# A change to a kernel

A Trainium2 kernel in Tile. Each change is traced through the code before it is run; then its result is given, and at the end why.

## The inputs

From the reference program:

~~~python
D_MODEL = 1024
BATCH = 1
SEQ = 256
DEPTH = 2
N_MIXERS = 2
N_MLA_LAYERS = (DEPTH + 1) // 2
N_SB_LAYERS = DEPTH // 2
BLOCK_Q = 128
EPS = 1e-6
MLA_HEADS = 8
MLA_Q_LORA = 384
MLA_KV_LORA = 256
MLA_NOPE = 128
MLA_ROPE = 64
MLA_V = 128
ROPE_THETA = 10000.0
POS_OFFSET_MAX = 4096
SB_HEADS = 8
SB_HEAD_DIM = D_MODEL // SB_HEADS
MEM_LEN = 256
MEM_HEADS = 4
MEM_HEAD_DIM = 128
D_FF = 4 * D_MODEL
NEG_BIG = -1e30
N_A_LAYERS = DEPTH // 2
N_B_LAYERS = DEPTH - N_A_LAYERS
ALPHA = (2.0 * DEPTH) ** 0.25
BETA = (8.0 * DEPTH) ** -0.25
LN_EPS = 1e-5
NEG_INF = -1e30
RET_HEADS = 4
RET_QK_DIM = D_MODEL // RET_HEADS
RET_V_DIM = 2 * D_MODEL // RET_HEADS
RET_CHUNK = 128
RET_IN = 2 * RET_HEADS * RET_QK_DIM + 2 * RET_HEADS * RET_V_DIM
NSA_HEADS = 16
NSA_GROUPS = 4
NSA_REP = NSA_HEADS // NSA_GROUPS
NSA_HEAD_DIM = D_MODEL // NSA_HEADS
N_BRANCH = 3
CMP_STRIDE = 16
CMP_LEN = 2 * CMP_STRIDE
CMP_HIDDEN = 256
SLC_BLOCK = 64
SLC_TOPK = 16
WINDOW = 512
Q_BLOCK = 128
def setup_inputs(seed=0):
    out = dict(first_inputs(seed))
    for name, value in second_inputs(seed + 1).items():
        if name != "x":
            out[name + "_2"] = value
    return out
def setup_inputs(seed=0):
    import zlib
    import numpy as np
    out = dict(_drawn_inputs(seed))
    spreads = {}
    factors = {'norm_mix': 3.725,
     'norm_cross': 8.0,
     'norm_mem': 7.554,
     'mla_g_q': 8.0,
     'mla_g_kv': 5.909,
     'ada_b_2': 3.32,
     'kv_ada_b_2': 29.213,
     'cmp_pe_2': 8.0,
     'cmp_b1_2': 62.566}
    for name, (base, spread) in spreads.items():
        noise = np.random.default_rng([zlib.crc32(name.encode()), seed]).standard_normal(out[name].shape)
        drawn = base * np.exp(spread * noise) if base else spread * noise
        out[name] = jnp.asarray(drawn.astype(out[name].dtype))
    for name, factor in factors.items():
        out[name] = (out[name] * factor).astype(out[name].dtype)
    return out
~~~

## The kernel

This version passes the check below. Parts that the changes do not touch are left out, as marked.

~~~python
import math
from contextlib import ExitStack
import numpy as np
import concourse.bass as bass
from concourse import mybir
F32 = mybir.dt.float32
F32R = mybir.dt.float32r
F16 = mybir.dt.float16
I32 = mybir.dt.int32
U32 = mybir.dt.uint32
AF = mybir.ActivationFunctionType
ALU = mybir.AluOpType
AX = mybir.AxisListType
PSUM = bass.MemoryType.PSUM
P = 128
S = 256
D = 1024
KT = D // P
# ... lines 19 to 21 left out
ALPHA = 4.0 ** 0.25
# ... lines 23 to 27 left out
PART = 64
GROUP = 4
EARLY = 32
# ... lines 31 to 80 left out
    cols, arrs, at = {}, [], 0
# ... lines 82 to 84 left out
        arrs.append(np.asarray(a, dtype=f))
    return np.ascontiguousarray(np.concatenate(arrs, axis=1)), cols
def _ret_tables():
# ... lines 88 to 90 left out
    ang = np.arange(S, dtype=f)[:, None] * theta[None, :]
# ... lines 92 to 102 left out
        dec.append(np.concatenate(full, axis=1))
    return np.ascontiguousarray(np.concatenate([cos, sin] + dec, axis=1).astype(f))
VEC = {}
# ... lines 106 to 123 left out
    at = 0
    for n, v in parts:
        VEC[n] = (at, at + v.shape[1])
        at += v.shape[1]
    return np.ascontiguousarray(np.concatenate([v for _, v in parts], axis=1))
def pack(a):
# ... lines 130 to 132 left out
    o["pos"] = np.ascontiguousarray(np.broadcast_to(a["positions"], (P, S)))
    o["crow"] = np.ascontiguousarray(np.broadcast_to(a["c_2"], (P, D)))
    o["vec"] = _vectors(a)
# ... lines 136 to 144 left out
    for h in range(H_MLA):
        b = h * (P + ROPE)
        r = b + P
        blocks.append(_tiles(uq, [slice(b, b + P),
                                  np.concatenate([np.arange(r, r + ROPE), np.arange(r + half, r + ROPE),
                                                  np.arange(r, r + half)])]))
        blocks.append(_tiles(ukv, [slice(h * 2 * P, h * 2 * P + P)]))
# ... lines 152 to 156 left out
    o["sb_qk"] = _pack_t(wq, [slice(s * D + h * P, s * D + (h + 1) * P) for h in range(8) for s in range(2)])
    o["sb_v"] = _pack_v(wq[:, 2 * D:])
    o["sb_o"] = _pack_t(a["sb_w_o"][0], group=GROUP)
    for i in range(2):
        o[f"xa_q{i}"] = _pack_t(a["xa_w_q"][i])
        o[f"xa_k{i}"] = _pack_t(a["xa_w_kv"][i][:, :512], group=GROUP)
# ... lines 163 to 167 left out
    o["ret_v"] = _pack_v(wr[:, 2 * D:4 * D])
    o["ret_qk"] = _pack_t(wr, [slice(s * D + h * 256 + j * P, s * D + h * 256 + (j + 1) * P)
                               for h in range(RET_H) for s in range(2) for j in range(2)])
    o["ret_g"] = _pack_t(wr[:, 4 * D:])
# ... lines 172 to 180 left out
    gate = np.concatenate([wi[:, D:], np.zeros((D, P - 48), wi.dtype)], axis=1)
# ... lines 182 to 188 left out
    for i in range(2):
# ... lines 190 to 193 left out
        o[f"peer_u{i}"] = np.ascontiguousarray(u.transpose(1, 3, 2, 0).reshape(NK, P, D))
        o[f"peer_v{i}"] = np.ascontiguousarray(a["peer_v_2"][i].reshape(NK, NK, D))
    ada = np.concatenate([a["ada_w_2"][0].T, a["ada_w_2"][1].T, a["kv_ada_w_2"].T], axis=0)
    o["ada"] = np.ascontiguousarray(ada.reshape(112, P, D))
    return o
class Stream:
    def __init__(self, k, plan):
        self.k = k
        self.grans = [g for _, gs in plan for g in gs]
        self.names = [name for name, gs in plan for _ in gs]
        self.raw = {}
# ... lines 205 to 208 left out
        self.at = 0
        self.col = 0
    def start(self):
        while self.next_dma < min(RAW_BUFS, len(self.grans)):
# ... lines 213 to 216 left out
        raw = self.k.stream.tile([P, 1024], F32, name="raw", bufs=RAW_BUFS)
        self.k.nc.sync.dma_start(raw, self.grans[g])
        self.raw[g] = raw
        self.next_dma += 1
    def _conv(self):
        g = self.next_conv
        k = self.k
        raw = self.raw.pop(g)
# ... lines 225 to 234 left out
        self.rests.append(rest)
# ... lines 236 to 239 left out
    def ahead(self):
        self.rest()
        while self.next_conv < min(self.at + AHEAD, len(self.grans)):
# ... lines 243 to 245 left out
    def block(self, name, cols):
        if self.col + cols > 1024:
            self.skip()
        if self.col == 0:
            self.conv.pop(self.at - 1, None)
            self.k.tick()
            self.ahead()
            self.k.run_posts()
# ... lines 254 to 265 left out
class TileSum:
    def __init__(self, k, ps, n, start=True):
        self.k, self.ps, self.n, self.start = k, ps, n, start
    def square(self, i, src):
        sq = self.k.act.tile([P, S], F32, name="sq", bufs=2)
        self.k.nc.scalar.activation(sq, src, AF.Square)
        self.add(i, sq)
    def add(self, i, x):
        k = self.k
        mm = k.nc.tensor.matmul
        if i == 0:
            self.acc = x
        elif i < self.n - 1:
            prev = self.acc
            if i == 1:
                self.acc = k.act.tile([P, S], F32, name="acc", bufs=2)
# ... lines 282 to 288 stand in the diff
    def __init__(self, tc, aps, ctx):
        self.tc, self.nc, self.a, self.ctx = tc, tc.nc, aps, ctx
        self.defer = []
        self.posts = []
        self.bg = []
        self.pool_share = 4
    def tick(self):
        for g in list(self.bg):
            try:
                next(g)
            except StopIteration:
                self.bg.remove(g)
    def drain_bg(self):
        while self.bg:
            self.tick()
    def logexp(self):
        self.nc.scalar.preload_act_table_set("natural_log_exp_and_others")
    def post(self, f):
        self.posts.append(f)
    def run_posts(self):
        p, self.posts = self.posts, []
        for f in p:
            f()
    def later(self, f, tiles=1):
        self.defer.append([tiles, f])
    def due(self, cap=3):
        for d in self.defer:
            d[0] -= 1
        run = [d for d in self.defer if d[0] <= 0][:cap]
        self.defer = [d for d in self.defer if d not in run]
        return [f for _, f in run]
    def flush(self):
        d, self.defer = self.defer, []
        for _, f in d:
            f()
    def c(self, name):
        a, b = self.ccols[name]
        return self.const[:, a:b]
    def v(self, name, i):
        a, b = VEC[name]
        assert a + i < b
        return self.vec[:, a + i:a + i + 1]
    def mm3(self, ps, wh, wl, xh, xl, start, stop):
        mm = self.nc.tensor.matmul
# ... lines 333 to 339 stand in the diff
            banks.append(t)
        mm = self.nc.tensor.matmul
        done = 0
        if self.ws.at == 0:
# ... lines 344 to 349 stand in the diff
                done += 1
                if self.ws.at == 0 and done == 2:
                    self.ws._conv()
                    self.ws.rest()
            self.run_posts()
            for n in range(GROUP):
                wh, wl = self.ws.block(name, P)
                o = banks[n // 2][:, n % 2, :]
                kw = dict(skip_group_check=True)
# ... lines 359 to 365 stand in the diff
        self.run_posts()
        for n in range(first, nt):
            ps = (psum or self.ps).tile([P, S], F32, name=tag)
            d = self.due()
            for i in range(kt):
                wh, wl = self.ws.block(name, P)
                self.mm3(ps, wh, wl, xh[:, i, :], xl[:, i, :], i == 0, i == kt - 1)
            for f in d:
                f()
            evac(n, ps)
    def lin_v(self, name, xh, xl, kt, cg, evac):
        mm = self.nc.tensor.matmul
        self.run_posts()
        for g in range(cg):
            pt = []
            for b in range(2):
                ps = self.ps.tile([P, 512], F32, name="lin")
                pt.append(ps)
            d = self.due()
            for i in range(kt):
                wh, wl = self.ws.block(name, 512)
                for b in range(2):
                    t = slice(b * P, (b + 1) * P)
                    mm(pt[b], xh[:, i, t], wh, start=i == 0, stop=False)
                    mm(pt[b], xl[:, i, t], wh, start=False, stop=False)
                    mm(pt[b], xh[:, i, t], wl, start=False, stop=i == kt - 1)
            for f in d:
                f()
            for b in range(2):
                evac(g, b, pt[b])
    def split(self, h, l, src, scale=None):
        vec = self.nc.vector
        self.run_posts()
        if scale is None:
            self.nc.scalar.activation(h, src, AF.Copy)
            self.post(lambda: vec.tensor_tensor(l, src, h.bitcast(F32), op=ALU.subtract))
        else:
            self.nc.scalar.activation(h, src, AF.Copy, scale=scale)
            self.post(lambda: vec.scalar_tensor_tensor(l, src, scale, h.bitcast(F32), op0=ALU.mult, op1=ALU.subtract))
    def rstd(self, ps, n, eps, pool, name, width=S, out=None):
        nc = self.nc
        v = pool.tile([P, width], F32, name="meanc", bufs=1)
        nc.vector.tensor_scalar(v, ps, 1.0 / n, eps, op0=ALU.mult, op1=ALU.add)
        return self.rstd_of(v, pool, name, width, out)
    def rstd_of(self, v, pool, name, width=S, out=None):
        nc = self.nc
        y = pool.tile([P, width], F32, name="modt", bufs=2)
        t = pool.tile([P, width], F32, name="modt", bufs=2)
# ... lines 414 to 420 left out
    def setup(self):
        nc, ctx, tc = self.nc, self.ctx, self.tc
        cp = ctx.enter_context(tc.tile_pool(name="const", bufs=1))
        self.cp = cp
        self.stream = ctx.enter_context(tc.tile_pool(name="stream", bufs=1))
        self.xp = ctx.enter_context(tc.tile_pool(name="xres", bufs=1))
        arr, self.ccols = _consts()
        self.const = cp.tile([P, arr.shape[1]], F32, name="consts")
        self.vec = cp.tile([P, self.a["vec"].shape[1]], F32, name="vecs")
        self.X = self.xp.tile([P, KT, S], F32, name="X")
        self.mod = cp.tile([P, 112], F32, name="mod")
        self.ident = self.c("ident")
        self.ones = cp.tile([P, P], F32, name="onesm")
        nc.vector.memset(self.ones, 1.0)
    def early_load(self, u):
        x = lambda c0, c1: self.nc.sync.dma_start(self.X[:, c0:c1, :], self.a["xT"][:, c0:c1, :])
        if u == 0:
            self.nc.sync.dma_start(self.vec, self.a["vec"])
            x(0, 2)
        elif u == 1:
# ... lines 441 to 447 stand in the diff
        nc, cp = self.nc, self.cp
        self.iota8 = cp.tile([P, P, 8], F16, name="iota8")
        nc.vector.tensor_copy(self.iota8, self.c("iota").unsqueeze(2).to_broadcast([P, P, 8]))
    def open_ps(self):
# ... lines 452 to 473 stand in the diff
        c2 = float(np.float32(round(rest * 2 ** 21) / 2 ** 21))
# ... lines 475 to 495 stand in the diff
        for j in range(112 + 2):
            if j < 112:
                t = pool.tile([P, D], F32, name="adaw", bufs=3)
                nc.sync.dma_start(t, self.a["ada"][j])
                tiles[j] = t
            if j >= 2:
                t = tiles.pop(j - 2)
                nc.vector.tensor_tensor_reduce(out=t, in0=t, in1=crow, scale=1.0, scalar=0.0,
                                               op0=ALU.mult, op1=ALU.add, accum_out=self.mod[:, j - 2:j - 1])
            yield
            if j % 4:
                yield
        a, b = VEC["ada_b"][0], VEC["kv_ada_b"][1]
        nc.vector.tensor_tensor(self.mod, self.mod, self.vec[:, a:b], op=ALU.add)
        for c0 in (8, 32, 48 + 8, 48 + 32, 96 + 8):
            nc.vector.tensor_scalar(self.mod[:, c0:c0 + 8], self.mod[:, c0:c0 + 8], 1.0, None, op0=ALU.add)
    def norm_begin(self, gname, gi, kts=KT, tag="x", pool=None, bank="sum"):
        st = {}
        pool = pool or self.act
        st["h"] = pool.tile([P, kts, S], F32R, name=tag + "h", bufs=1)
        st["l"] = pool.tile([P, kts, S], F32R, name=tag + "l", bufs=1)
        st["ps"] = self.ps.tile([P, S], F32, name=bank, bufs={"sum": 1, "o": 1, "s": 2}[bank])
        st["g"], st["gi"], st["kts"] = gname, gi, kts
        st["sum"] = TileSum(self, st["ps"], kts)
        return st
# ... lines 521 to 528 stand in the diff
        def evac(n, ps):
            x = self.X[:, n, :]
            if scale is None:
                nc.vector.tensor_tensor(x, ps, x, op=ALU.add)
            else:
                t = self.act.tile([P, S], F32, name="modt", bufs=2)
                nc.vector.tensor_tensor(t, ps, scale, op=ALU.mult)
                nc.vector.tensor_tensor(x, t, x, op=ALU.add)
            if nxt is not None:
                self.norm_tile(nxt, n, x)
# ... lines 539 to 549 stand in the diff
        nc = self.nc
        s = pool.tile([P, 384], F32, name="ss", bufs=sb)
        mx = pool.tile([P, 2], F32, name="mx", bufs=5)
        sm = pool.tile([P, 2], F32, name="sm", bufs=5)
# ... lines 554 to 579 left out
    def out_bank(self):
        self.run_posts()
# ... lines 582 to 584 left out
        mm = self.nc.tensor.matmul
# ... lines 586 to 589 left out
    class Pipe:
        def __init__(self, steps, lag):
            self.steps, self.lag, self.q = steps, list(lag) + [0], []
        def push(self, h):
            self.q.append([h, 0, None, 0])
            self.run()
        def run(self):
# ... lines 597 to 605 left out
        def drain(self):
            while self.q:
                self.run()
        def pre(self, every, head=lambda e: e):
            def f(i):
                if i % every == 0:
                    self.run()
                while any(head(e[0]) <= i for e in self.q):
                    self.run()
            return f
        def gen(self):
            while self.q:
                self.run()
                yield
    def mla(self):
# ... lines 621 to 627 stand in the diff
            krot = mp.tile([P, S], F32, name="krot")
            kpe = mp.tile([P, S], F32, name="kpe")
# ... lines 630 to 635 stand in the diff
                    self.norm_tile(cq, n, p)
                elif n < 5:
                    self.norm_tile(ckv, n - 3, p)
                    if n == 4:
                        rr["x"] = rs()
# ... lines 641 to 647 stand in the diff
                    r2 = self.act.tile([P, S], F32, name="mean", bufs=1)
                    nc.vector.tensor_mul(r2, r, r)
                    v = mp.tile([P, 2, S], F32, name="vqk")
                    for j, (st, m) in enumerate(((cq, QL), (ckv, KVL))):
                        nc.vector.scalar_tensor_tensor(v[:, j, :], st["ps"], 1.0 / m, r2, op0=ALU.mult, op1=ALU.mult)
# ... lines 653 to 656 left out
                        nc.vector.tensor_mul(rr[key], rr[key], r)
                    nc.vector.tensor_tensor(rqcs, rr["q"], self.cs, op=ALU.mult)
                    nc.vector.tensor_tensor(kpe, kpe, self.cs, op=ALU.mult)
# ... lines 660 to 668 stand in the diff
                if g == 0 and b == 0:
                    pk = self.ps.tile([P, S], F32, name="o", bufs=1)
                    nc.tensor.matmul(pk, self.c("dup"), kpe, start=True, stop=True)
# ... lines 672 to 675 left out
                nc.scalar.activation(V[:, b, g * 512:(g + 1) * 512], p, AF.Copy, scale=rkcol[:, b:b + 1])
            self.mem_k(0, lat_norms)
            self.iota_table()
            self.bg.append(self.ada_gen())
# ... lines 680 to 682 left out
            oh = mp.tile([P, KT, S], F32R, name="oh")
            ol = mp.tile([P, KT, S], F32R, name="ol")
# ... lines 685 to 694 left out
            def out(h, pT):
                c = slice(h * P, (h + 1) * P)
                o = self.pv(pT, V[:, 0, c], V[:, 1, c])
                self.split(oh[:, h, :], ol[:, h, :], o)
            pipe = self.Pipe([lambda h, _: scores(*h), lambda h, s: self.soft_norm(*s), lambda h, s: tr(h, s),
                              lambda h, t: out(h[0], t)], (1, 1, 1))
            for h in range(H_MLA):
                dst = []
                for j in range(3):
                    t = mp.tile([P, S], F32, name=f"qk{j}", bufs=2)
                    dst.append(t)
                def evac_q(n, p):
                    nc.vector.tensor_tensor(dst[n], p, (rq, rqcs)[n], op=ALU.mult)
                def evac_k(n, p):
                    nc.vector.tensor_tensor(dst[2], p, rr["k"], op=ALU.mult)
                self.lin_t("mla_heads", cq["h"], cq["l"], 3, 2, evac_q)
                self.lin_t("mla_heads", ckv["h"], ckv["l"], 2, 1, evac_k)
                self.later(lambda h=h, dst=dst: pipe.push((h, dst)), 2)
            self.flush()
            self.bg.append(pipe.gen())
            self.mem_v(0)
            pipe.drain()
            self.nxt = self.norm_begin("norm_cross", 0)
            self.resid("mla_o", oh, ol, KT, self.nxt)
    def mem_load(self):
        self.memn = self.mempool.tile([P, KT, S], F32, name="memn")
        self.nc.sync.dma_start(self.memn, self.a["memT"])
    def mem_k(self, i, hook=None):
        nc = self.nc
        mp = self.mempool
        mk = self.memkv.tile([P, 4, S], F32, name="memk", bufs=2)
        if i == 0:
            st = self.norm_begin("norm_mem", 0, pool=mp, tag="m", bank="s")
            self.mk, self.mst, self.mem_r = [mk], [st], None
        else:
            st = {"h": mp.tile([P, KT, S], F32R, name="mh", bufs=1), "l": mp.tile([P, KT, S], F32R, name="ml", bufs=1)}
            self.mk.append(mk)
            self.mst.append(st)
# ... lines 733 to 745 stand in the diff
        for n in range(4):
            nc.gpsimd.tensor_tensor(mk[:, n, :], mk[:, n, :], self.mem_r, op=ALU.mult)
    def cols(self, r, dst):
# ... lines 749 to 751 left out
        self.nc.vector.tensor_copy(dst, pt.rearrange("p (j k) -> p j k", k=P)[:, :2, 0])
# ... lines 753 to 758 left out
    def cross(self, i):
        nc, tc = self.nc, self.tc
        st = self.nxt
        rs = self.late(st, D, "rs")
        mm = nc.tensor.matmul
        scale = P ** -0.5
        with tc.tile_pool(name="cross", bufs=1, reuse_waits="tile") as mp:
            oh = mp.tile([P, 4, S], F32R, name="coh")
            ol = mp.tile([P, 4, S], F32R, name="col")
# ... lines 768 to 794 left out
            def out(h, pT):
                o = self.out_bank()
                for m in range(2):
                    mm(o, self.mv[i][:, m, h * P:(h + 1) * P], pT[:, m * S:(m + 1) * S], start=m == 0, stop=m == 1)
                self.split(oh[:, h, :], ol[:, h, :], o)
            pipe = self.Pipe([lambda h, _: scores(*h), lambda h, s: norm(*s), lambda h, s: tr(h, s),
                              lambda h, t: out(h[0], t)], (1, 1, 1))
            def evac(n, p):
                q = mp.tile([P, S], F32, name="q", bufs=2)
                nc.vector.tensor_tensor(q, p, rs(), op=ALU.mult)
                self.later(lambda: pipe.push((n, q)))
            self.lin_t(f"xa_q{i}", st["h"], st["l"], KT, 4, evac)
            self.flush()
            if i == 0:
                self.bg.append(pipe.gen())
                self.mem_k(1)
                self.mem_v(1)
                pipe.drain()
            self.nxt = self.norm_begin("norm_mlp", i * KT)
            self.resid(f"xa_o{i}", oh, ol, 4, self.nxt, pre=pipe.pre(1, lambda e: e[0]))
    def mlp(self, i):
        nc, tc = self.nc, self.tc
        st = self.nxt
        rs = self.late(st, D, "rs")
        with tc.tile_pool(name="mlp", bufs=1, reuse_waits="tile") as mp:
            yh = mp.tile([P, 32, S], F32R, name="yh")
            yl = mp.tile([P, 32, S], F32R, name="yl")
            def evac(n, p):
# ... lines 823 to 828 left out
                if n == 1:
                    rs()
            self.lin_t(f"mlp_in{i}", st["h"], st["l"], KT, 32, evac)
            r2 = mp.tile([P, S], F32, name="r2")
            nc.vector.tensor_mul(r2, rs(), rs())
            if i == 0:
                self.nxt = self.norm_begin("norm_mix", KT)
            else:
                self.nxt = self.norm_begin("norm_final", 0)
            self.resid(f"mlp_out{i}", yh, yl, 32, self.nxt, scale=r2)
    def sb(self):
        nc, tc = self.nc, self.tc
        st = self.nxt
        rs = self.late(st, D, "rs")
        mm = nc.tensor.matmul
        scale = P ** -0.5
        with tc.tile_pool(name="sb", bufs=1, reuse_waits="tile") as mp:
            V = mp.tile([P, 2, D], F32, name="V")
            rcol = mp.tile([P, 2], F32, name="rcol")
            box = {}
            def evac_v(g, b, p):
                if "r" not in box:
                    box["r"] = rs()
                    self.cols(box["r"], rcol)
                nc.scalar.activation(V[:, b, g * 512:(g + 1) * 512], p, AF.Copy, scale=rcol[:, b:b + 1])
            self.lin_v("sb_v", st["h"], st["l"], KT, 2, evac_v)
            oh = mp.tile([P, KT, S], F32R, name="oh")
            ol = mp.tile([P, KT, S], F32R, name="ol")
# ... lines 857 to 873 left out
            def sums(h, zs):
# ... lines 875 to 878 left out
                mm(p[:, P:256], self.ones, sp[:, 256:384], start=False, stop=True)
# ... lines 880 to 887 left out
                return z
            def out(h, a):
                c = slice(h * P, (h + 1) * P)
# ... lines 891 to 897 stand in the diff
                    t = mp.tile([P, S], F32, name=f"qk{j}", bufs=2)
# ... lines 899 to 909 stand in the diff
        t = self.act.tile([P, S], F32, name="modt", bufs=2)
        (eng or self.nc.vector).tensor_scalar(t, src, self.modcol(sc, n), self.modcol(sh, n), op0=ALU.mult, op1=ALU.add)
        self.split(h, l, t)
    def final(self):
        nc = self.nc
# ... lines 915 to 925 stand in the diff
            self.nc.gpsimd.tensor_scalar(x, x, ALPHA, None, op0=ALU.mult)
    def ret(self):
        nc, tc = self.nc, self.tc
        mm = nc.tensor.matmul
        xh, xl = self.h1
        with tc.tile_pool(name="ret", bufs=1, reuse_waits="tile") as mp:
# ... lines 932 to 934 left out
            V = mp.tile([P, 2, 2048], F32, name="V")
            on = mp.tile([P, 16, S], F32, name="on")
            yh = mp.tile([P, 16, S], F32R, name="yh")
            yl = mp.tile([P, 16, S], F32R, name="yl")
            def evac_v(g, b, p):
                m = mp.tile([P, 1], F32, name="vm", bufs=4)
                v = V[:, b, g * 512:(g + 1) * 512]
# ... lines 942 to 944 left out
            self.lin_v("ret_v", xh, xl, KT, 4, evac_v)
# ... lines 946 to 955 left out
            def out(h, a):
                pss = self.ps.tile([P, S], F32, name="sum", bufs=1)
                for d in range(4):
                    c = slice(h * 512 + d * P, h * 512 + (d + 1) * P)
                    o = self.pv(a, V[:, 0, c], V[:, 1, c])
                    sq = self.act.tile([P, S], F32, name="sq", bufs=2)
                    nc.scalar.activation(sq, o, AF.Square)
                    nc.vector.tensor_copy(on[:, h * 4 + d, :], o)
                    mm(pss, self.ones, sq, start=d == 0, stop=d == 3)
                return pss
            def norm(h, pss):
                r = self.rstd(pss, RET_DV, LN_EPS, self.act, "rs")
# ... lines 968 to 970 left out
            pipe = self.Pipe([lambda h, _: scores(*h), lambda h, s: out(h[0], s), lambda h, t: norm(h[0], t)], (1, 1))
            for h in range(RET_H):
# ... lines 973 to 975 left out
                def evac(n, p):
# ... lines 977 to 979 left out
                    dst = (q, k)[n // 2]
# ... lines 981 to 983 left out
                    nc.vector.tensor_mul(dst[:, 0, :], x1, cos)
                    nc.gpsimd.tensor_mul(t1, x2, sin)
                    nc.vector.tensor_tensor(dst[:, 0, :], dst[:, 0, :], t1, op=ALU.subtract)
                    nc.vector.tensor_mul(dst[:, 1, :], x1, sin)
                    nc.gpsimd.tensor_mul(t2, x2, cos)
                    nc.vector.tensor_tensor(dst[:, 1, :], dst[:, 1, :], t2, op=ALU.add)
                self.lin_t("ret_qk", xh, xl, KT, 4, evac)
                self.later(lambda h=h, q=q, k=k: pipe.push((h, (q, k))))
            def evac_g(n, p):
# ... lines 993 to 995 left out
                self.split(yh[:, n, :], yl[:, n, :], sg)
                if pipe.q:
                    self.later(pipe.run)
            self.lin_t("ret_g", xh, xl, KT, 16, evac_g)
            self.flush()
            pipe.drain()
            self.logexp()
# ... lines 1003 to 1010 stand in the diff
            b = self.vec[:, b0 + c * KT:b0 + (c + 1) * KT]
            nc.vector.tensor_tensor(t[:, 2 * j, :], g, self.mod[:, sc:sc + KT], op=ALU.mult)
            nc.vector.tensor_tensor(t[:, 2 * j + 1, :], b, self.mod[:, sc:sc + KT], op=ALU.mult)
            nc.vector.tensor_tensor(t[:, 2 * j + 1, :], t[:, 2 * j + 1, :], self.mod[:, sh:sh + KT], op=ALU.add)
            self.lnab[sc, sh] = t[:, 2 * j, :], t[:, 2 * j + 1, :]
        ab = self.cp.tile([P, 2, 3 * KT], F32, name="lnx")
        for i, c0 in enumerate((g0, b0)):
            nc.vector.tensor_scalar(ab[:, i, :], self.vec[:, c0:c0 + 3 * KT], ALPHA, None, op0=ALU.mult)
# ... lines 1019 to 1028 left out
    def ln_stats(self):
        nc = self.nc
        self.flush()
        mean = self.act.tile([P, S], F32, name="mean", bufs=1)
        m2 = self.act.tile([P, S], F32, name="meanc", bufs=1)
        nc.vector.tensor_scalar(mean, self.ln_ps[:, 0, :], 1.0 / D, None, op0=ALU.mult)
        for n in range(KT):
            nc.gpsimd.tensor_tensor(self.X[:, n, :], self.X[:, n, :], mean, op=ALU.subtract)
        nc.vector.tensor_tensor(m2, mean, mean, op=ALU.mult)
        nc.vector.scalar_tensor_tensor(m2, self.ln_ps[:, 1, :], 1.0 / D, m2, op0=ALU.mult, op1=ALU.subtract)
        nc.vector.tensor_scalar(m2, m2, 0.0, LN_EPS, op0=ALU.max, op1=ALU.add)
        self.ln_r = self.rstd_of(m2, self.act, "rs")
    def ln_resid(self, name, yh, yl, kt, layer, which):
        ps = self.ps.tile([P, 2, S], F32, name="sum", bufs=1)
        self.ln_begin(ps)
        self.lin_t(name, yh, yl, kt, KT, lambda n, p: self.ln_in(n, p, layer, which))
        self.ln_stats()
    def ln_tile(self, n):
        x = self.X[:, n, :]
        self.nc.vector.tensor_tensor(x, x, self.ln_r, op=ALU.mult)
    def ln_map(self, n, h, l, ab):
        nc = self.nc
        a, b = (v[:, n:n + 1] for v in ab)
        x = self.X[:, n, :]
        t = self.act.tile([P, S], F32, name="modt", bufs=2)
        nc.scalar.activation(h[:, n, :], x, AF.Identity, scale=a, bias=b)
        nc.vector.tensor_scalar(t, x, a, b, op0=ALU.mult, op1=ALU.add)
        nc.vector.tensor_tensor(l[:, n, :], t, h[:, n, :].bitcast(F32), op=ALU.subtract)
# ... lines 1057 to 1060 left out
    def ln_store(self, c, store):
        nc = self.nc
        for n in range(KT):
            x = self.X[:, n, :]
            self.ln_tile(n)
# ... lines 1066 to 1071 left out
    def peer(self, layer):
        nc, tc = self.nc, self.tc
        mm = nc.tensor.matmul
        es = ExitStack()
        hh = self.act.tile([P, KT, S], F32R, name="xh", bufs=1)
        hl = self.act.tile([P, KT, S], F32R, name="xl", bufs=1)
        for n in range(KT):
            self.ln_tile(n)
            self.ln_map(n, hh, hl, self.lnab[layer * 48 + 32, layer * 48 + 24])
# ... lines 1081 to 1093 left out
        tp = tk.enter_context(tc.tile_pool(name="topk", bufs=1, reuse_waits="tile"))
        pe = tk.enter_context(tc.tile_pool(name="pe", bufs=2, space=PSUM, reuse_waits="tile"))
        keys = tp.tile([P, 16, NK], F32, name="keys")
        nc.scalar.dma_start(keys, self.a[f"peer_k{layer}"])
        sv, si = [], []
        for b in range(2):
            t = tp.tile([P, 16, TOPK], F32, name=f"sv{b}")
            sv.append(t)
            t = tp.tile([P, 16, TOPK], U32, name=f"si{b}")
            si.append(t)
        work = []
        def top16(vals, idx, src):
            nc.vector.max(vals[:, 0:8], src)
            nc.vector.max_index(idx[:, 0:8], vals[:, 0:8], src)
            nc.vector.match_replace(src, vals[:, 0:8], src, -3e38)
            nc.vector.max(vals[:, 8:16], src)
            nc.vector.max_index(idx[:, 8:16], vals[:, 8:16], src)
        spt = {}
        def evac_q(n, p):
            q = tp.tile([P, S], F32, name="q", bufs=2)
            nc.scalar.copy(q, p)
            def score():
# ... lines 1116 to 1122 left out
                if n % 4 == 3:
                    for b in range(2):
                        s = tp.tile([P, 4, NK], F32, name=f"sc{b}", bufs=3)
                        nc.scalar.copy(s.rearrange("p a b -> p (a b)"), spt[b])
                        for j in range(4):
                            work.append(lambda b=b, j=j, s=s: top16(sv[b][:, n - 3 + j, :], si[b][:, n - 3 + j, :],
                                                                    s[:, j, :]))
            self.later(score)
        def tile2(shape, dt, name):
            r = []
            for b in range(2):
                t = tp.tile(shape, dt, name=f"{name}{b}", bufs=1)
                r.append(t)
            return r
        def route():
            done = 0
            while done < 32:
# ... lines 1140 to 1143 left out
                yield
# ... lines 1145 to 1153 left out
            yield
            yield
            for b in range(2):
                for h in range(8):
                    top16(cv[b][:, h, :], ci[b][:, h, :], comb[b][:, h, :, :].rearrange("p a b -> p (a b)"))
                    yield
            ix = []
            for j in range(2):
                ix.append(tile2([P, P], F32, f"ix{j}"))
# ... lines 1163 to 1218 left out
        def u_chunks(c0, c1, dst, per=None):
# ... lines 1220 to 1267 left out
        ab = es.enter_context(tc.tile_pool(name="ab", bufs=1, reuse_waits="tile"))
# ... lines 1269 to 1313 left out
        ps = pw.tile([P, 2, S], F32, name="w")
# ... lines 1315 to 1319 left out
    def nsa(self):
        nc, tc = self.nc, self.tc
        mm = nc.tensor.matmul
        with ExitStack() as es:
# ... lines 1324 to 1326 left out
            h1 = self.act.tile([P, KT, S], F32R, name="xh", bufs=1), self.act.tile([P, KT, S], F32R, name="xl", bufs=1)
# ... lines 1328 to 1358 left out
            def zbuild(c, p, swapped):
                for e in range(2):
                    for par in range(2):
                        src = nat[:, c * 2 + p, :] if e == par else swapped
# ... lines 1363 to 1366 left out
            def evac_k(n, p):
# ... lines 1368 to 1385 left out
            pg = self.ps.tile([P, 2, 256], F32, name="lin")
# ... lines 1387 to 1413 left out
            oh = mp.tile([P, KT, S], F32R, name="kh")
            ol = mp.tile([P, KT, S], F32R, name="kl")
# ... lines 1416 to 1450 left out
            acc = {}
# ... lines 1452 to 1489 left out
            pipe = self.Pipe([s0, sn, s1, s2], (2, 1, 2))
# ... lines 1491 to 1501 left out
            pipe.drain()
            self.ln_resid("nsa_o", oh, ol, KT, 1, 0)
def plan_of(stages, a):
# ... lines 1505 to 1510 left out
    def peer(i):
        u, v = f"peer_u{i}", f"peer_v{i}"
        late = PART - EARLY
# ... lines 1514 to 1529 left out
def body(tc, aps, out, stages=STAGES):
    nc = tc.nc
    with ExitStack() as ctx:
# ... lines 1533 to 1542 left out
        if "mla" in stages:
            k.mempool = mem.enter_context(tc.tile_pool(name="mem", bufs=1))
# ... lines 1545 to 1549 left out
        for s in stages:
# ... lines 1551 to 1569 left out
            elif s == "ret":
                if s == stages[0]:
# ... lines 1572 to 1574 left out
                    k.h1 = (k.act.tile([P, KT, S], F32R, name="xh", bufs=1),
                            k.act.tile([P, KT, S], F32R, name="xl", bufs=1))
# ... lines 1577 to 1613 left out
~~~

## The check

Each version is built for the chip and then run in the instruction-level simulator with its race detector on. The run must end, and the outputs must be finite and agree with the reference within bounds. A version can fail by a data race, a semaphore race, a deadlock, NaN or inf, wrong values, a read of memory that it has not written, or a refusal by the build. The simulator fills memory that was never written with NaN and refuses most reads of bytes that still belong to an earlier tile. Tile gives a tile its slot at its first write; tiles of one tag take their slots in the order in which the code first writes them, while other ready work may be reordered; a deadlock over slots is found when the kernel is built. The race detector takes semaphore waits and drains, with what follows from them, as order. Queue order serves between TensorE's matmuls and transposes, except in the row-tile case below; on another engine it does not order a compute instruction's write after an earlier compute instruction's read, whatever the distance. It also counts as data races, when nothing orders them, two engines on one PSUM bank and 32-partition quadrant, reads included; two matmuls from different row tiles of one tiling mode into one bank and quadrant; and two Pool instructions in which different Q7 cores both read or both write the same 16 partitions, the cores being counted from each operand's start partition. A wait on an engine's compute instruction covers its earlier compute instructions. Most reads of SBUF or PSUM bytes last written under another tensor's name are refused, padding included.

## Change 1, to the kernel above

~~~diff
--- before.py
+++ after.py
@@ -282,7 +282,7 @@
             k.nc.gpsimd.tensor_tensor(self.acc, prev, x, op=ALU.add)
         if i == self.n - 2:
             acc = self.acc
-            k.later(lambda: mm(self.ps, k.ones, acc, start=self.start, stop=False, skip_group_check=True))
+            k.later(lambda: mm(self.ps, k.ones, acc, start=self.start, stop=False, skip_group_check=True), 2)
         if i == self.n - 1:
             k.later(lambda: mm(self.ps, k.ones, x, start=False, stop=True, skip_group_check=True))
 class Kern:
@@ -333,7 +333,7 @@
         mm(ps, wh, xh, start=start, stop=False)
         mm(ps, wh, xl, start=False, stop=False)
         mm(ps, wl, xh, start=False, stop=stop)
-    def lin_head(self, name, xh, xl, kt, evac, psum, tag, pre=None, look=5):
+    def lin_head(self, name, xh, xl, kt, evac, psum, tag, pre=None, look=5, hook=None):
         banks = []
         for j in range(GROUP // 2):
             t = psum.tile([P, 2, S], F32, name=tag)
@@ -344,6 +344,7 @@
             self.ws._conv()
             self.ws.rest()
         for i in range(kt):
+            d = self.due(2)
             self.run_posts()
             while pre and done < min(i + look, kt):
                 pre(done)
@@ -359,7 +360,10 @@
                 mm(o, wh, xh[:, i, :], start=i == 0 and n % 2 == 0, stop=False, **kw)
                 mm(o, wh, xl[:, i, :], start=False, stop=False, **kw)
                 mm(o, wl, xh[:, i, :], start=False, stop=i == kt - 1, **kw)
-        self.flush()
+            for f in d:
+                f()
+            if hook:
+                hook(i)
         for n in range(GROUP):
             evac(n, banks[n // 2][:, n % 2, :])
     def lin_t(self, name, xh, xl, kt, nt, evac, psum=None, tag="lin", first=0):
@@ -441,7 +445,6 @@
             x(2, 4)
             x(4, 6)
             x(6, 8)
-            self.rope_load()
         elif u == 3:
             self.nc.sync.dma_start(self.const, self.a["consts"])
     def iota_table(self):
@@ -452,22 +455,20 @@
         es = ExitStack()
         self.ps = es.enter_context(self.tc.tile_pool(name="ps", bufs=3, space=PSUM, reuse_waits="tile"))
         return es
-    def rope_load(self):
-        if not hasattr(self, "mempool"):
-            return
+    def rope_table(self, room):
+        nc = self.nc
         self.cs = self.mempool.tile([P, S], F32, name="cs")
-        self.pos = self.act.tile([P, S], I32, name="modt", bufs=2)
-        self.nc.sync.dma_start(self.pos, self.a["pos"])
-    def rope_table(self):
-        nc, tp = self.nc, self.act
-        pi = self.pos
-        ang = tp.tile([P, S], F32, name="mean", bufs=1)
-        t = tp.tile([P, S], F32, name="meanc", bufs=1)
         inv, ph, pht = (self.v("rope", i) for i in range(3))
-        nc.vector.tensor_copy(ang, pi)
+        ang, t = room[:, 0:S], room[:, S:2 * S]
+        pos = room[:, 2 * S:3 * S].bitcast(I32)
+        nc.sync.dma_start(pos, self.a["pos"])
+        yield
+        nc.vector.tensor_copy(ang, pos)
         nc.vector.tensor_scalar(ang, ang, inv, None, op0=ALU.mult)
+        yield
         nc.vector.tensor_scalar(t, ang, 1.0 / TWO_PI, pht, op0=ALU.mult, op1=ALU.add)
         nc.vector.tensor_scalar(t, t, 12582912.0, None, op0=ALU.add)
+        yield
         nc.vector.tensor_scalar(t, t, -12582912.0, None, op0=ALU.add)
         c1 = 6.28125
         rest = TWO_PI - c1
@@ -475,21 +476,28 @@
         c3 = rest - c2
         for cst in (c1, c2, c3):
             nc.vector.scalar_tensor_tensor(ang, t, -cst, ang, op0=ALU.mult, op1=ALU.add)
+            yield
         nc.vector.tensor_scalar(ang, ang, ph, None, op0=ALU.add)
         nc.vector.tensor_scalar(ang, ang, 3.1415925, -3.1415925, op0=ALU.min, op1=ALU.max)
+        yield
         nc.scalar.activation(self.cs, ang, AF.Sin)
+        self.logexp()
     def silu_c(self):
         nc = self.nc
         self.crow = self.adap.tile([P, D], F32, name="crow", bufs=1)
         e = self.adap.tile([P, D], F32, name="adaw", bufs=3)
         nc.sync.dma_start(self.crow, self.a["crow"])
+        yield
+        yield
         nc.scalar.activation(e, self.crow, AF.Exp, scale=-1.0)
+        yield
         nc.scalar.activation(e, e, AF.Ln, bias=1.0)
+        yield
         nc.scalar.activation(e, e, AF.Exp, scale=-1.0)
         nc.vector.tensor_tensor(self.crow, self.crow, e, op=ALU.mult)
     def ada_gen(self):
         nc, pool = self.nc, self.adap
-        self.silu_c()
+        yield from self.silu_c()
         yield
         crow = self.crow
         tiles = {}
@@ -521,8 +529,9 @@
     def norm_tile(self, st, n, src):
         st["sum"].square(n, src)
         self.split(st["h"][:, n, :], st["l"][:, n, :], src, self.v(st["g"], st["gi"] + n))
-    def norm_finish(self, st, n, name, out=None):
-        self.flush()
+    def norm_finish(self, st, n, name, out=None, flush=True):
+        if flush:
+            self.flush()
         return self.rstd(st["ps"], n, EPS, self.act, name, out=out)
     def resid(self, name, oh, ol, kt, nxt, scale=None, pre=None):
         nc = self.nc
@@ -539,11 +548,11 @@
         if pre:
             self.lin_head(name, oh, ol, kt, evac, self.ps, "lin", pre=pre, look=1)
         self.lin_t(name, oh, ol, kt, KT, evac, first=GROUP if pre else 0)
-    def late(self, st, n, name):
+    def late(self, st, n, name, flush=True):
         box = {}
         def get():
             if "r" not in box:
-                box["r"] = self.norm_finish(st, n, name)
+                box["r"] = self.norm_finish(st, n, name, flush=flush)
             return box["r"]
         return get
     def soft_causal(self, ps, scale, pool, sb=3):
@@ -621,7 +630,7 @@
         nc, tc, ps = self.nc, self.tc, self.ps
         self.mem_load()
         st = self.norm_begin("norm_mix", 0, bank="s")
-        rs = self.late(st, D, "rs")
+        rs = self.late(st, D, "rs", flush=False)
         with tc.tile_pool(name="mla", bufs=1, reuse_waits="tile") as mp:
             cq = self.norm_begin("g_q", 0, 3, "cq", mp)
             ckv = self.norm_begin("g_kv", 0, 2, "ckv", mp, bank="o")
@@ -630,6 +639,7 @@
             rqcs = mp.tile([P, S], F32, name="rqcs")
             rkcol = mp.tile([P, 2], F32, name="rkcol")
             V = mp.tile([P, 2, D], F32, name="V")
+            self.bg.append(self.rope_table(V[:, 0, :]))
             rr = {}
             def evac(n, p):
                 if n < 3:
@@ -641,7 +651,7 @@
                 else:
                     nc.scalar.copy(kpe, p)
             def lat_norms(n):
-                if n == KT - 1:
+                if n == 4:
                     self.run_posts()
                     self.flush()
                     r = rr["x"]
@@ -660,9 +670,6 @@
                     nc.vector.tensor_tensor(kpe, kpe, r, op=ALU.mult)
             def pre(i):
                 self.norm_tile(st, i, self.X[:, i, :])
-                if i == KT - 1:
-                    self.rope_table()
-                    self.logexp()
             self.lin_head("mla_dkv", st["h"], st["l"], KT, evac, self.ps, "lin", pre=pre)
             self.lin_t("mla_dkv", st["h"], st["l"], KT, 6, evac, first=GROUP)
             def evac_v(g, b, p):
@@ -733,13 +740,11 @@
         def pre(n):
             if i == 0:
                 self.norm_tile(st, n, self.memn[:, n, :])
-                if hook:
-                    hook(n)
             else:
                 self.split(st["h"][:, n, :], st["l"][:, n, :], self.memn[:, n, :], self.v("norm_mem", i * KT + n))
         def evac_k(n, p):
             nc.scalar.copy(mk[:, n, :], p)
-        self.lin_head(f"xa_k{i}", st["h"], st["l"], KT, evac_k, self.ps, "lin", pre=pre)
+        self.lin_head(f"xa_k{i}", st["h"], st["l"], KT, evac_k, self.ps, "lin", pre=pre, hook=hook)
         if self.mem_r is None:
             self.mem_r = self.norm_finish(st, D, "memr", self.mempool)
             self.mem_col = self.mempool.tile([P, 2], F32, name="memcol")
@@ -891,7 +896,7 @@
                 o = self.pv(a, V[:, 0, c], V[:, 1, c])
                 self.split(oh[:, h, :], ol[:, h, :], o)
             pipe = self.Pipe([lambda h, _: scores(*h), lambda h, s: sums(h, s), lambda h, t: weights(*t),
-                              lambda h, t: out(h[0], t)], (1, 1, 1))
+                              lambda h, t: out(h[0], t)], (2, 1, 1))
             for h in range(8):
                 dst = []
                 for j in range(2):
@@ -899,11 +904,11 @@
                     dst.append(t)
                 def evac(n, p):
                     nc.vector.tensor_tensor(dst[n], p, box["r"], op=ALU.mult)
+                    self.later(pipe.run if n == 0 else lambda h=h, dst=dst: pipe.push((h, dst)))
                 self.lin_t("sb_qk", st["h"], st["l"], KT, 2, evac)
-                self.later(lambda h=h, dst=dst: pipe.push((h, dst)))
             self.flush()
             self.nxt = self.norm_begin("norm_cross", KT)
-            self.resid("sb_o", oh, ol, KT, self.nxt, pre=pipe.pre(2, lambda e: e[0]))
+            self.resid("sb_o", oh, ol, KT, self.nxt, pre=pipe.pre(1, lambda e: e[0]))
     def modcol(self, base, n):
         return self.mod[:, base + n:base + n + 1]
     def modulate(self, h, l, src, sc, sh, n, eng=None):
@@ -915,11 +920,13 @@
         st = self.nxt
         r = self.norm_finish(st, D, "rs")
         self.h1 = self.act.tile([P, KT, S], F32R, name="xh", bufs=1), self.act.tile([P, KT, S], F32R, name="xl", bufs=1)
+        self.ln_r = r
+        for n in range(KT):
+            self.ln_tile(n)
+            self.ln_map(n, *self.h1, self.lnab["final"])
         for n in range(KT):
             x = self.X[:, n, :]
-            nc.vector.scalar_tensor_tensor(x, x, self.v("norm_final", n), r, op0=ALU.mult, op1=ALU.mult)
-            self.modulate(self.h1[0][:, n, :], self.h1[1][:, n, :], x, 8, 0, n)
-        self.scale_x()
+            nc.gpsimd.tensor_scalar(x, x, self.v("norm_final", n), ALPHA, op0=ALU.mult, op1=ALU.mult)
     def scale_x(self):
         for n in range(KT):
             x = self.X[:, n, :]
@@ -1003,8 +1010,10 @@
             self.ln_resid("ret_o", yh, yl, 16, 0, 0)
     def ln_cols(self):
         nc = self.nc
-        t = self.cp.tile([P, 8, KT], F32, name="lnab")
-        self.lnab = {}
+        t = self.cp.tile([P, 9, KT], F32, name="lnab")
+        self.lnab = {"final": (t[:, 8, :], self.mod[:, 0:KT])}
+        f0 = VEC["norm_final"][0]
+        nc.vector.tensor_tensor(t[:, 8, :], self.vec[:, f0:f0 + KT], self.mod[:, KT:2 * KT], op=ALU.mult)
         g0, b0 = VEC["ln_g"][0], VEC["ln_b"][0]
         for j, (c, sc, sh) in enumerate(((0, 32, 24), (1, 104, 96), (1, 56, 48), (2, 80, 72))):
             g = self.vec[:, g0 + c * KT:g0 + (c + 1) * KT]
~~~

### Trace

**1. The diff, hunk by hunk.**
- `TileSum.add`: the deferred start matmul gets `tiles=2`. The deferred stop matmul keeps the default 1. Both write the norm's PSUM bank (`sum`, `o` or `s`).
- `lin_head`: new `hook`. Each k trip takes `d = self.due(2)` and runs it after the matmuls. The `self.flush()` before the evacuations is removed.
- `early_load`, `rope_load`, `rope_table`: the rope table becomes a background generator working in `V[:, 0, :]`.
- `silu_c`: becomes a generator with yields.
- `norm_finish`, `late`: optional `flush`. `mla` uses `flush=False` for `rs`.
- `mla`: `lat_norms` acts at n == 4, as a `lin_head` hook at the end of trip i.
- `mem_k`: passes the hook through.
- `sb`: lag (2, 1, 1), `pipe.run` deferred after n == 0, `pre(1)`.
- `final`: uses `ln_tile`, `ln_map` and `lnab["final"]`, then a Pool `tensor_scalar` on X.
- `ln_cols`: `lnab` grows to 9 × 8 floats.

**2. How the defer list orders entries.** `later` appends `[tiles, f]`. `due` does `d[0] -= 1` on every entry and takes those `<= 0`. An entry appended earlier with 2 can therefore be overtaken by one appended later with 1, unless a `due` falls between the two appends. The question for each TileSum is whether a `due` runs between its call for tile n-2 and its call for tile n-1.

**3. Eight-tile norm from `pre` in `lin_head` (look=5).** At i=0, pre 0..4 run; at i=1, pre 5; at i=2, pre 6 appends start[2]. At i=3, `due` makes it 1, then pre 7 appends stop[1]. At i=4, `due(2)` brings both to 0 and returns start, then stop. They run after trip 4's matmuls, in the right order. The separate `while pre and done` work at `ws.at == 0` only triggers a conversion. With `flush=False`, `rs()` at evac n=4 comes after that, so its bank is complete.

**4. Eight-tile norm from `resid`.** Evac(6) in `lin_t` appends start[2]. Tile 7's `due` makes it 1, and evac(7) appends stop[1]. The next `due` or `flush` runs start, then stop. With a `pre`, `lin_head` evacuates 0..3 together, but tiles 6 and 7 still belong to `lin_t`. Order holds here too.

**5. The three-tile norm `cq`.** `cq = self.norm_begin("g_q", 0, 3, "cq", mp)` gives n=3 in bank `sum`. Its tiles come from `evac(n < 3)`, with `lin_head("mla_dkv", ...)` evacuating `for n in range(GROUP): evac(n, ...)`, and no `due` in that loop.
- evac(0): `self.acc = x`.
- evac(1): i=1 equals n-2, so `acc = sq0 + sq1` on Pool, and start is appended: [2].
- evac(2): i=2 equals n-1, so stop is appended: [1].
- evac(3): `norm_tile(ckv, 0, p)`, with n=2 and i=0 equal to n-2, appends ckv start [2].

Then `lin_t(..., first=GROUP)` starts with n=4 and `d = self.due()`. The counts become cq start 1, cq stop 0, ckv start 1. Only cq **stop** is returned, and it runs after tile 4's matmuls. Evac(4) appends ckv stop [1].

At n=5, `due` returns cq start, ckv start and ckv stop, three entries, which is the cap. So cq start runs after cq stop.

**6. Could anything flush in between?** `split` calls `run_posts`, which empties `posts`, not `defer`. The printed part of `block` ticks the generators, converts ahead and runs posts; `rope_table` does not flush. `rs()` at n=4 was made with `flush=False`, and comes after the stop has run anyway. The old `self.flush()` stood before the evacuations, so it would not have covered these entries; formerly both counts were 1 and kept their order. `lat_norms` flushes only later, in `mem_k`. The reversal stands.

**7. What the bank then holds.** TensorE completes matmuls in program order. The stop matmul has `start=False` and adds or overwrites with ones·sq2. The start matmul has `start=True`: by the Trainium skill's PSUM page a `first_mm` matmul clears the bits and overwrites its output. Both cover the same 256 columns and all partitions, so the bank ends as ones·(sq0+sq1). The third tile's squares, 128 of the 384 elements, are gone. `skip_group_check=True` stands on both calls, so that check is switched off.

`lat_norms` then forms `v[:, 0, :]` from `st["ps"]` scaled by `1.0 / m` with m=QL. The mean square is about two thirds of the right one, so rq is about 1.22 times too large. `evac_q` multiplies every MLA query by rq or `rqcs`. The softmax logits grow by the same factor, and the inputs scale `mla_g_q` by 8, so the attention is peaked and sensitive. The error is finite.

**8. Does the early accumulating matmul itself stop the run?** It is the first write of that bank. If its bits are clear it overwrites. If they were set over NaN fill, the sum would be NaN; nothing else reads the bank before the start matmul. A refusal here is possible but not shown by the code.

**9. ckv.** Start is appended in evac(3), `due` at n=4 takes it to 1, stop is appended in evac(4), and both fall due at n=5 in order. This one is right.

**10. Rope generator timing.** It has seven yields, so it ends on the eighth tick. `lin_head` dkv uses 8 × 512 columns, 4 ticks; `lin_t` uses 2 × 8 × 128, 2 ticks; `mem_k` trips 0, 2 and 4 give 3. That is nine before `hook(4)`, so `self.cs` is written before `lat_norms` reads it. V's scratch use and V's later ACT writes share one tile, and Tile tracks that dependency.

**11. Remaining places.** In `final`, X·r, then a = g·(1+scale) and b = shift, then X·g·ALPHA, matches the old arithmetic; c0=8 had its 1 added. Where `ln_cols` is called is left out. The Pool operands are all in SBUF. In `sb`, `dst` and `h` are bound by defaults, and q/k evacuation precedes the push. `silu_c` only spreads its work over more ticks; the drain before `mod` is used is left out.

**12. Weighing.** The cq reversal is fixed at trace time and occurs on every schedule. It raises no race, since both matmuls sit on TensorE, and no deadlock follows from it. The forecast is a finite but wrong MLA query scale, carried into the output. A complaint about accumulating into an unwritten bank is the lesser possibility.

Verdict before the run: it gives wrong values (chance of passing: 4 in 100).

### Result

The version deadlocked.

~~~text
DeadlockException: Deadlock detected!
Tile raw_8824 (needed by I-8825, InstDMACopy from kernel.py::218) is waiting for a slot of tag 'raw' (without tag= or offset=, a tile's tag is its name) of pool 'stream' (bufs=4); all of that tag's slots are held by raw_8597, raw_8628, raw_8664, raw_8694.
Tile xh_8761 (needed by I-8765, InstActivation from kernel.py::1063) is waiting for a slot of tag 'xh' (without tag= or offset=, a tile's tag is its name) of pool 'act' (bufs=1); all of that tag's slots are held by xh_7643.
If the tiles on a line above must be live at the same time, raise bufs= for their tag or give some of them another tag.
  line 1618, in kernel: with tile.TileContext(nc) as tc:
~~~

## Trying a fix

`xh_8761`, first written by I-8765 in `ln_map`'s activation, is `final`'s new `h1`; `xh_7643`, likely the `norm_final` tile, holds the only `xh` slot. The last `norm_tile` in `resid` leaves `split`'s subtraction in `posts`, still to read `xh_7643` and `X[:, 7, :]`. Formerly `modulate` entered `split`, whose `run_posts` came before the new write. `ln_map` runs no posts, so the subtraction is traced after `ln_tile` and the Pool scaling of X: it waits for `ln_map`'s reads, while `ln_map` waits for the slot. `raw_8824`, with four held slots, is likely stuck behind that. The posts must run before `ln_tile` touches X, hence in `final`. The separate reversal of step 5 is also mended: short sums return to a count of 1.

~~~diff
--- before.py
+++ after.py
@@ -283,5 +283,6 @@
         if i == self.n - 2:
             acc = self.acc
-            k.later(lambda: mm(self.ps, k.ones, acc, start=self.start, stop=False, skip_group_check=True), 2)
+            k.later(lambda: mm(self.ps, k.ones, acc, start=self.start, stop=False, skip_group_check=True),
+                    2 if self.n == KT else 1)
         if i == self.n - 1:
             k.later(lambda: mm(self.ps, k.ones, x, start=False, stop=True, skip_group_check=True))
@@ -919,4 +920,5 @@
         nc = self.nc
         st = self.nxt
+        self.run_posts()
         r = self.norm_finish(st, D, "rs")
         self.h1 = self.act.tile([P, KT, S], F32R, name="xh", bufs=1), self.act.tile([P, KT, S], F32R, name="xl", bufs=1)
~~~

The last subtraction now reads the old `xh` and the unscaled X before either is replaced, so the slot frees without waiting for `ln_map`. With counts of 1, tile 4's `due` returns the `cq` start, the `cq` stop and the `ckv` start, exactly the cap of 3 and in order; the `ckv` stop follows at tile 5. Eight-tile sums keep their longer delay. No tile is added. A race or another fault in the unsimulated rope, `sb` or left-out code remains the main risk. Chance of passing: 82 in 100.

The patched version passed the check.

The run bears out the `posts` cycle: with both hunks in, the build and the simulated run pass, though not on a chip. The patch cures the fault for the check. The added `run_posts` only restores the old order, and the count hunk gives up the longer delay for the short sums alone. The `run_posts` hunk was not run alone, so the reversal's effect is not proven. That `xh_7643` is the `norm_final` tile rested partly on left-out lines. The posts need not run before `ln_tile` touches any of X, as the try says: the queued subtraction reads only `X[:, 7, :]`, and before the change it was emitted after `X[:, 0, :]` had been scaled.

## Why change 1 failed

A tile's only slot is free when its last reader is done, so a postponed reader must not come to depend on work that waits for that slot. Here it did: emitted after the Pool scaling of `X[:, 7, :]`, it had to wait for that write, which waits for `ln_map`'s reads, and `ln_map` waits for the one slot of `xh`. Before the change `self.run_posts()` at the head of `split`, reached through `modulate`, kept that order.

For the short sums the rule is that the matmul with `start=True` has to come first in its bank. Equal counts kept that before the change.

On a chip. The build stops while the instructions are being ordered, so no program exists and nothing reaches a chip.

The trace in hindsight. Step 11 was incomplete. It closed `final` with "matches the old arithmetic", checking values and not what the removed `modulate` call did on the way. The printed code showed the gap: `split` ends with `self.post(...)`, `flush` touches only `defer`, and neither `ln_tile` nor `ln_map` runs posts. Step 6 had itself separated `posts` from `defer`, for another place.

Step 12's "no deadlock follows from it" holds for the cq reversal but left `final` uncovered, so the verdict was right that the version fails and wrong about how. The reversal of steps 5 to 7 does follow from the printed lines: stop returned at n=4, start at n=5. The build stopped first, so its numerical effect was not run. The patched version does not have it, since sums of fewer than `KT` tiles count 1 for both matmuls.

To carry over. When a change replaces a helper that also runs postponed instructions, list what is still queued there and check that no queued reader is left to wait, through an overwrite of its source, on work that needs the slot it holds. Emitting the reader before both the next tile's first write and the overwrite of its source is a safe order.
